# A change to a kernel

A Trainium2 kernel in raw Bass. Each change is traced through the code before it is run; then its result is given, and at the end why.

## The inputs

From the reference program:

~~~python
D_MODEL = 1024
BATCH = 1
SEQ = 512
DEPTH = 2
N_A = DEPTH // 2
N_B = DEPTH - N_A
N_HEADS = 16
HEAD_DIM = D_MODEL // N_HEADS
CONV_W = 31
FFN_DIM = 2816
FFN_CONV_W = 3
PLE_DIM = 256
Q_BLOCK = 128
LN_EPS = 1e-5
DN_ALPHA = (2.0 * DEPTH) ** 0.25
DN_BETA = (8.0 * DEPTH) ** -0.25
D_MIX = D_MODEL
GLA_HEADS = 4
GLA_DK = 64
GLA_DV = 128
GLA_WIDTH = GLA_HEADS * GLA_DV
GLA_KEY_WIDTH = GLA_HEADS * GLA_DK
GLA_GATE_RANK = 16
GLA_GATE_TEMP = 16.0
GLA_CHUNK = 64
MLA_HEADS = 4
MLA_NOPE = 128
MLA_ROPE = 64
MLA_QK = MLA_NOPE + MLA_ROPE
MLA_DV = 128
MLA_WIDTH = MLA_HEADS * MLA_DV
MLA_Q_RANK = 256
MLA_KV_RANK = 128
ROPE_THETA = 10000.0
EPS = 1e-6
IN_SPLITS = (GLA_KEY_WIDTH, GLA_KEY_WIDTH, GLA_WIDTH, GLA_GATE_RANK, GLA_WIDTH,
             MLA_Q_RANK, MLA_KV_RANK, MLA_ROPE, MLA_WIDTH)
D_IN = sum(IN_SPLITS)
_drawn_inputs = setup_inputs
def setup_inputs(seed=0):
    out = dict(first_inputs(seed))
    for name, value in second_inputs(seed + 1).items():
        if name != "x":
            out[name + "_2"] = value
    return out
def setup_inputs(seed=0):
    import zlib
    import numpy as np
    out = dict(_drawn_inputs(seed))
    spreads = {}
    factors = {'a_pw1_b': 4.223,
     'a_dw_b': 3.973,
     'a_ln_g': 7.214,
     'a_ln_b': 8.0,
     'ffn_conv_b': 6.864,
     'b_gla_gate_2': 8.0,
     'gla_norm_g_2': 4.676,
     'mla_q_norm_g_2': 8.0,
     'mla_kv_norm_g_2': 8.0,
     'q_head_g_2': 8.0,
     'k_head_g_2': 8.0}
    for name, (base, spread) in spreads.items():
        noise = np.random.default_rng([zlib.crc32(name.encode()), seed]).standard_normal(out[name].shape)
        drawn = base * np.exp(spread * noise) if base else spread * noise
        out[name] = __import__('jax').numpy.asarray(drawn.astype(out[name].dtype))
    for name, factor in factors.items():
        out[name] = (out[name] * factor).astype(out[name].dtype)
    return out
~~~

## The kernel

This version passes the check below. Parts that the changes do not touch are left out, as marked.

~~~python
from contextlib import ExitStack
import concourse.bass as bass
from concourse import mybir
ALU = mybir.AluOpType
ACT = mybir.ActivationFunctionType
AX = mybir.AxisListType
F32 = mybir.dt.float32
FR = mybir.dt.float32r
BF = mybir.dt.bfloat16
I32 = mybir.dt.int32
S = 512
D = 1024
KD = 8
# ... lines 14 to 16 left out
ALPHA = 4.0 ** 0.25
# ... lines 18 to 21 left out
LNEXP = 6
def grouped(mat, nk, cols, g):
    out = []
    for c0 in range(0, len(cols), g):
        out += [(mat, k, c) for k in range(nk) for c in cols[c0:c0 + g]]
    return out
# ... lines 28 to 32 left out
def weight_order():
    o = []
    def align():
        while len(o) % 4:
            o.append(None)
    for f in range(8):
        o.extend([("pw1", k, f) for k in range(KD)] + [("pw1", k, 8 + f) for k in range(KD)])
    o += grouped("pw2", KD, list(range(8)), 4)
    for layer in range(2):
        if layer == 1:
            o += grouped("wq", KD, list(range(8)), 4)
            o += grouped("wk", KD, list(range(8)), 4)
# ... lines 45 to 47 left out
            o += grouped("wo", KD, list(range(8)), 1)
        for f0 in range(0, 8, 4):
            o += grouped(f"pg{layer}", KD, list(range(f0, f0 + 4)), 4)
            o += grouped(f"pp{layer}", 2, list(range(f0, f0 + 4)), 1)
        o += ffn_order(layer)
        o += grouped(f"down{layer}", FT, list(range(8)), 1)
# ... lines 54 to 68 stand in the diff
def param_order():
    o = [("b1", 16), ("dww", 8 * TAPS), ("dwb", 8), ("lng", 8), ("lnb", 8), ("b2", 8)]
    for i in range(2):
        o += [(f"mixg{i}", 8), (f"mixb{i}", 8), (f"fcw{i}", 3 * FT), (f"fcb{i}", FT),
              (f"fg{i}", 8), (f"fb{i}", 8), (f"ng{i}", 8), (f"bgg{i}", 2), (f"glag{i}", 1),
              (f"mqg{i}", 2), (f"mkvg{i}", 1), (f"qgn{i}", 1), (f"qga{i}", 1), (f"qgb{i}", 1),
              (f"kgn{i}", 1), (f"kga{i}", 1), (f"kgb{i}", 1)]
    at, n = {}, 0
    for name, w in o:
        at[name] = n
        n += w
# ... lines 80 to 87 stand in the diff
        self.count = {}
    def put(self, eng, fn, *deps, inc=True, sem=None, by=1):
        sem = sem or eng
        tok = None
        if inc:
            self.count[sem] = self.count.get(sem, 0) + by
            tok = (sem, self.count[sem])
        self.items[eng].append((fn, flat(deps), sem if inc else None, by))
        return tok
    def last(self):
        return [(e, self.count[e]) for e in ("pe", "act", "dve", "pool") if e in self.count]
    def emit(self, eng, e, sems):
        seen = {}
        for fn, deps, sem, by in self.items[eng]:
            for s, v in deps:
                if seen.get(s, 0) < v:
# ... lines 104 to 122 left out
    def __init__(self, t, free=()):
        self.t = t
        self.free = list(free)
def build(nc, a, out):
# ... lines 127 to 131 left out
    def sb(stack, name, shape, dt=F32):
        return stack.enter_context(nc.sbuf_tensor(name, shape, dt))
    with ctx:
        bank = [Buf(ctx.enter_context(nc.psum_tensor(f"bank{i}", [128, 512], F32))) for i in range(8)]
        cst = sb(ctx, "cst", [128, NCONST])
        prm = sb(ctx, "prm", [128, npar])
        identb = sb(ctx, "identb", [128, 128], BF)
        msb = sb(ctx, "msb", [128, 128], BF)
        mml = sb(ctx, "mml", [128, 128], BF)
        acc_s = Buf(sb(ctx, "acc_s", [128, S]))
        acc_q = Buf(sb(ctx, "acc_q", [128, S]))
        X = sb(ctx, "X", [128, KD, S])
        XH = sb(ctx, "XH", [128, KD, S], FR)
        XL = sb(ctx, "XL", [128, KD, S], FR)
# ... lines 146 to 149 left out
        def C(name, rows=slice(0, 128)):
            o, n = CONST[name]
            return cst[rows, o:o + n]
        def P(name, j=0, rows=slice(0, 128)):
            return prm[rows, par[name] + j:par[name] + j + 1]
        def act(o, i, f, *deps, bias=None, scale=None, accum=None):
            kw = {}
            if bias is not None:
                kw["bias"] = bias
            if scale is not None:
                kw["scale"] = scale
            if accum is not None:
                kw["accum_out"] = accum
            return q.put("act", lambda e: e.activation(o, i, f, **kw), *deps)
        def stt(o, i0, s, i1, op0, op1, *deps):
            return q.put("dve", lambda e: e.scalar_tensor_tensor(out=o, in0=i0, scalar=s, in1=i1,
                                                                  op0=op0, op1=op1), *deps)
        def tt(o, i0, i1, op, *deps, eng="dve"):
            return q.put(eng, lambda e: e.tensor_tensor(o, i0, i1, op), *deps)
        def ts(o, i0, s1, s2, op0, op1, *deps, eng="dve"):
            if op1 is None:
                return q.put(eng, lambda e: e.tensor_scalar(o, i0, s1, None, op0), *deps)
            return q.put(eng, lambda e: e.tensor_scalar(o, i0, s1, s2, op0, op1), *deps)
        def cp(o, i, *deps, eng="dve"):
            return q.put(eng, lambda e: e.tensor_copy(o, i), *deps)
        def table(n):
            q.put("act", lambda e: e.add_instruction(mybir.InstLoadActFuncSet(
                name=nc.get_next_instruction_name(), engine=mybir.EngineType.Activation, act_func_set_id=n)), inc=False)
        def mm(o, l, r, start, stop, *deps, inc=False):
            return q.put("pe", lambda e: e.matmul(o, l, r, start=start, stop=stop, skip_group_check=True),
                         *deps, inc=inc)
        def dma(sem, o, i, *deps, eng="sp"):
            return q.put(eng, lambda e: e.dma_start(o, i), *deps, sem=sem, by=16)
        def split(h, l, x, *deps, hi="act"):
            if hi == "act":
                t = act(h, x, ACT.Copy, *deps)
            else:
                t = cp(h, x, *deps)
            return tt(l, x, h.bitcast(F32), ALU.subtract, t, *deps)
        t_c = dma("d_c", cst[:, :], a["consts"])
# ... lines 190 to 196 left out
        def make_unit(u):
            r, h, l = wraw[u % RAW], wh[u % SLOTS], wl[u % SLOTS]
            t1 = act(h.t[:, :], r.t[:, :], ACT.Copy, ready[("raw", u)], h.free)
            t2 = tt(l[:, :], r.t[:, :], h.t[:, :].bitcast(F32), ALU.subtract, t1, ready[("raw", u)], h.free)
# ... lines 201 to 210 left out
        def take(what, n=1):
            while order[state["pos"]] is None:
                skip()
            p = state["pos"]
# ... lines 215 to 219 left out
            state["pos"] += n
            s = u % SLOTS
            ends = state["pos"] % NU == 0
            return (wh[s].t[:, j * 128:(j + n) * 128], wl[s][:, j * 128:(j + n) * 128], ready[u], ends, wh[s])
        def skip():
            p = state["pos"]
            if p % NU == 0:
                ensure(p // NU)
# ... lines 228 to 233 stand in the diff
                xh, xl, dep = rhs(k)
                for c, b in zip(cols, banks):
                    h, l, wd, ends, slot = take((mat, k, c))
                    o = b.t[:, 0:n]
                    last = k == nk - 1
                    mm(o, h, xh, k == 0, False, wd, dep, b.free if k == 0 else None)
                    mm(o, h, xl, False, False)
                    t = mm(o, l, xh, False, last, inc=last or ends)
                    if ends:
# ... lines 243 to 248 stand in the diff
            got = [bank[(nb[0] + i) % pool] for i in range(n)]
            nb[0] += n
            return got
        def linear(mat, nk, cols, g, rhs, evac, pool=6):
            for c0 in range(0, len(cols), g):
                cc = cols[c0:c0 + g]
                bb = banks(len(cc), pool)
                for c, b, t in zip(cc, bb, group(mat, nk, cc, bb, rhs)):
                    b.free = [evac(c, b.t, t)]
        def token_major(mat, nk, c0, bb, lhs):
            toks = []
            for k in range(nk):
                h, l, wd, ends, slot = take((mat, k, c0), 4)
                xh, xl, dep = lhs(k)
                for i, b in enumerate(bb):
                    ts_ = slice(i * 128, (i + 1) * 128)
                    last = k == nk - 1
                    mm(b.t[:, :], xh[:, ts_], h, k == 0, False, wd, dep, b.free if k == 0 else None)
                    mm(b.t[:, :], xl[:, ts_], h, False, False)
                    t = mm(b.t[:, :], xh[:, ts_], l, False, last, inc=last or (ends and i == 3))
                    if last:
# ... lines 270 to 275 stand in the diff
                self.b = [Buf(sb(stack, f"{name}{i}", shape, dt), free) for i in range(n)]
                self.n = 0
            def get(self):
                self.n += 1
                return self.b[(self.n - 1) % len(self.b)]
        tmp = Ring(ctx, "tmp", 4, [128, S])
        sqr = Ring(ctx, "sqr", 2, [128, S])
        t_idb = act(identb[:, :], C("ident"), ACT.Copy, t_c)
        act(msb[:, :], C("msb"), ACT.Copy, t_c)
        act(mml[:, :], C("mml"), ACT.Copy, t_c)
        t_cb = [("act", q.count["act"])]
        class Stats:
            def __init__(self, centred=True, eng="dve"):
                self.c, self.eng, self.n = centred, eng, 0
                self.b = bank[6]
            def add(self, x, dep):
                if self.n == 0:
                    self.x0, self.d0 = x, dep
                    self.tq = act(acc_q.t[:, :], x, ACT.Square, dep, acc_q.free)
# ... lines 295 to 304 left out
            def rows(self):
# ... lines 306 to 311 left out
            def done(self, n, eps):
                m, v, r, nm = st[:, 0:4], st[:, 4:8], st[:, 8:12], st[:, 12:16]
# ... lines 314 to 322 left out
                tr = q.put("pool", lambda e: e.tensor_tensor(r, v, C("mhalf")[:, 0:4], ALU.pow), t1, t_c)
                da = tmp.get()
                idb = C("ident").unsqueeze(1).broadcast_to([128, 4, 128])
                t2 = tt(da.t[:, :].rearrange("p (j n) -> p j n", j=4), idb,
# ... lines 327 to 330 left out
                if self.c:
                    t3 = stt(nm, m, -1.0, r, ALU.mult, ALU.mult, tr)
                    db = tmp.get()
                    t4 = tt(db.t[:, :].rearrange("p (j n) -> p j n", j=4), idb,
# ... lines 335 to 339 left out
        def normalise(sx, src, dst, dh, dl, g, b, func=ACT.Identity, free=()):
# ... lines 341 to 353 left out
        xh = lambda f: XH[:, f, :]
        xl = lambda f: XL[:, f, :]
        ph = ExitStack()
# ... lines 357 to 533 left out
        s3, over = ffn(0, xt, q.last())
        xt = normalise(s3, xa, xa, xh, xl, "fg0", "fb0")
        ph = ExitStack()
        Q = sb(ph, "Q", [128, KD, S])
        K = sb(ph, "K", [128, KD, S])
        pair = {n: Ring(ph, n, 2, [128, S], FR, over) for n in ("qh", "ql", "kh", "kl")}
# ... lines 540 to 631 left out
        def sb_out(h, am, te):
            hp, r = h // 2, slice(64 * (h % 2), 64 * (h % 2) + 64)
            ob = bank[6 + hp % 2]
# ... lines 635 to 652 left out
        cur = sb_scores(0)
        so = sb_soft(0, *cur)
        prev = None
        for h in range(16):
            if h < 15:
                nxt = sb_scores(h + 1)
            if prev:
                to.append(sb_out(h - 1, *prev))
            zt = sb_sum(cur[0], so)
            if h < 15:
                so = sb_soft(h + 1, *nxt)
            prev = sb_exp(h, cur[0], zt)
            cur = nxt
        to.append(sb_out(15, *prev))
        to = to[1::2]
        s4 = Stats()
        def evac_wo(c, b, t):
            t = stt(xa(c), xa(c), ALPHA, b[:, :], ALU.mult, ALU.add, t)
            s4.add(xa(c), t)
            return t
        linear("wo", KD, list(range(8)), 1, lambda k: (xh(k), xl(k), to[k]), evac_wo)
        s4.done(D, 1e-5)
        over = q.last()
        ph.close()
        xt = normalise(s4, xa, xa, xh, xl, "mixg1", "mixb1", free=over)
        s5, over = ffn(1, xt, over)
        xt = normalise(s5, xa, xa, xh, xl, "fg1", "fb1")
# ... lines 680 to 708 stand in the diff
        gk = sb(ph, "gk", [128, 2, S])
        gv = sb(ph, "gv", [128, 4, S])
        gates = sb(ph, "gates", [128, 8, S])
        lab = sb(ph, "lab", [128, 2, S])
        eb = sb(ph, "eb", [128, 2, S])
        PT = sb(ph, "PT", [128, 4, S])
        ket = PT[:, 0:2, :].rearrange("p a (b n) -> p (a b) n", b=2)
        atm = [PT[:, 2 + i, :] for i in range(2)]
        stt_ = sb(ph, "states", [128, 2, 8, 128])
        cq = sb(ph, "cq", [128, 2, S])
        ckv = sb(ph, "ckv", [128, S])
        kpa = sb(ph, "kpa", [128, S])
# ... lines 721 to 745 stand in the diff
            s = Stats(centred=False)
            for f in range(KD):
                s.add(xa(f), xt[f])
            tprev = ("pe", q.count["pe"])
            s.done(D, 1e-6)
            ht = []
            for f in range(KD):
                u = tmp.get()
                t = stt(u.t[:, :], xa(f), P("ng" + L, f), bank[6].t[:, :], ALU.mult, ALU.mult, s.ta, u.free)
                t1 = split(xh(f), xl(f), u.t[:, :], t, tprev, xt[f])
                u.free = [t1]
                ht.append(t1)
            bank[6].free = [t]
            rh = lambda k: (xh(k), xl(k), ht[k])
            fl = over if layer == 0 else q.last()
            atf = [[q.put("dve", lambda e, i=i: e.memset(atm[i], 0.0), fl)] for i in range(2)]
            lrb = tmp.get()
            lr = lrb.t
            got = {}
            def to_sbuf(dst):
                def evac(c, b, t):
                    t = act(dst(c), b[:, :], ACT.Copy, t, fl)
                    got[c] = t
                    return t
                return evac
            def evac0(c, b, t):
                if c == 0:
                    act(kpa[0:64, :], b[0:64, :], ACT.Copy, t, fl)
                    t1 = act(kpa[64:128, :], b[0:64, :], ACT.Copy, t, fl)
                    t2 = cp(lr[64:80, :], b[64:80, :], t, t1, lrb.free)
                    for r0, r1 in ((0, 32), (32, 0), (64, 32), (96, 0)):
                        t2 = cp(kpb[r0:r0 + 32, :], b[r1:r1 + 32, :], t, t1, fl)
                    got[c] = [t1, t2]
                    return t2
# ... lines 780 to 796 stand in the diff
                u, v = tmp.get(), tmp.get()
                t = ts(u.t[:, :], b.t[:, :], P("bgg" + L, i), None, ALU.add, None, t, u.free)
                b.free = [t]
                t = stt(v.t[:, :], u.t[:, :], -1.0, u.t[:, :], ALU.mult, ALU.min, t, v.free)
                t = act(v.t[:, :], v.t[:, :], ACT.Exp, t)
                t = act(v.t[:, :], v.t[:, :], ACT.Ln, t, bias=1.0)
                t = stt(u.t[:, :], u.t[:, :], 0.0, v.t[:, :], ALU.min, ALU.subtract, t)
                v.free = [t]
                t = q.put("dve", lambda e, i=i, u=u: e.tensor_tensor_scan(
                    lab[:, i, :], C("scan"), u.t[:, :], 0.0, ALU.mult, ALU.add), t, fl)
# ... lines 807 to 813 stand in the diff
                t = act(u.t[:, :], lab[:, i, :], ACT.Exp, tb[i], u.free, scale=-0.0625)
                lc = lab[:, i, :].rearrange("p (c n) -> p c n", c=8)
                bl = lc[:, :, 63:64].broadcast_to([128, 8, 64])
                t2 = tt(v.t[:, :].rearrange("p (c n) -> p c n", c=8), bl, lc, ALU.subtract, tb[i], v.free)
                t2 = act(v.t[:, :], v.t[:, :], ACT.Exp, t2, scale=0.0625)
# ... lines 819 to 824 stand in the diff
                    t3 = q.put("pe", lambda e, o=o, x=x: e.transpose(o, x, C("ident")), t2, b.free, inc=j == 3)
                v.free = [t3]
# ... lines 827 to 861 stand in the diff
                for p in range(4):
                    c = slice(p * 128, (p + 1) * 128)
                    t = mm(b.t[:, c], gk[r, i, c], gq[r, i, c], True, True, tki[i], tqd[i],
                           b.free if p == 0 else None, inc=p == 3)
                ta_ = []
                for p in range(4):
                    c = slice(p * 128, (p + 1) * 128)
# ... lines 869 to 884 stand in the diff
                rs.free = [t]
# ... lines 886 to 910 stand in the diff
                t = act(kraw[c], b[:, :], ACT.Copy, t, tla)
# ... lines 912 to 924 stand in the diff
                t2 = stt(v.t[:, :], xb_, gb, sinT[:, :], ALU.mult, ALU.mult, deps, v.free)
                t3 = tt(dst, u.t[:, :], v.t[:, :], ALU.add, t1, t2, free)
                u.free = [t3]
                v.free = [t3]
# ... lines 929 to 985 stand in the diff
                xn[c] = t
# ... lines 987 to 993 stand in the diff
        sems = {n: ctx.enter_context(nc.semaphore("s_" + n)) for n in names}
        block = ctx.enter_context(nc.Block())
        @block.sync
        def _(e):
            q.emit("sp", e, sems)
            e.wait_ge(sems["d_o"], q.count["d_o"])
        @block.tensor
        def _(e):
            q.emit("pe", e, sems)
        @block.scalar
        def _(e):
            q.emit("act", e, sems)
        @block.vector
        def _(e):
            q.emit("dve", e, sems)
        @block.gpsimd
        def _(e):
            q.emit("pool", e, sems)
def lay_out(x):
# ... lines 1013 to 1016 left out
    for i in range(2):
# ... lines 1018 to 1024 left out
        gq, gk, gv, lr, gg, cq, ck, kp, mg = (w[:, a:b] for a, b in zip(edges, edges[1:]))
# ... lines 1026 to 1038 left out
    at, npar = param_order()
    pr = np.zeros((128, npar), np.float32)
    def put(name, v):
        v = v.reshape(-1, 128).T
        pr[:, at[name]:at[name] + v.shape[1]] = v
# ... lines 1044 to 1068 left out
    return {"wstream": ws, "params": pr, "xt": turn(f["x"][0], KD),
            "pt": np.stack([turn(f["p"][i, 0], 2) for i in range(2)]),
            "pos": np.ascontiguousarray(f["positions_2"]), "wgu": np.ascontiguousarray(f["w_gla_gate_up_2"])}
def constants():
    import numpy as np
    c = np.zeros((128, NCONST), np.float32)
    def put(name, v):
        o, n = CONST[name]
        c[:, o:o + n] = v
    i, j = np.meshgrid(np.arange(128), np.arange(128), indexing="ij")
    put("ident", i == j)
    put("ones", 1.0)
    put("tri", np.where(i >= j, -1.0, 0.0))
    put("msb", np.where(i >= j, NEG, 0.0))
    put("mml", np.where(j > i, NEG, 0.0))
    put("mgl", (i <= j) & (i // 64 == j // 64))
    put("scan", np.arange(512)[None, :] % 64 != 0)
    p = np.arange(128)[:, None]
    put("invf", np.float32(10000.0) ** (-(2.0 * (p % 32)).astype(np.float32) / np.float32(64)))
    put("sgn", np.where(p % 64 < 32, -1.0, 1.0))
# ... lines 1089 to 1094 stand in the diff
    import concourse.bacc as _bacc
    from concourse import mybir as _mybir
    from concourse.bass_utils import run_bass_kernel_spmd as _run
    nc = _bacc.Bacc("TRN2", target_bir_lowering=False, num_devices=1)
    arrays = lay_out(inputs)
    arrays["consts"] = constants()
# ... lines 1101 to 1109 left out
~~~

## The check

Each version is built for the chip and then run in the instruction-level simulator with its race detector on. The run must end, and the outputs must be finite and agree with the reference within bounds. A version can fail by a data race, a semaphore race, a deadlock, NaN or inf, wrong values, a read of memory that it has not written, or a refusal by the build. The simulator fills memory that was never written with NaN and refuses most reads of bytes that still belong to an earlier tile.

## Change 1, to the kernel above

~~~diff
--- before.py
+++ after.py
@@ -54,15 +54,15 @@
     for layer in range(2):
         align()
         o += grouped(f"in{layer}", KD, list(range(4)), 4)
-        o += grouped(f"in{layer}", KD, list(range(4, 8)), 4)
+        o += grouped(f"in{layer}", KD, list(range(12, 20)), 4)
         align()
         o += [(f"in{layer}", k, 8 + c) for k in range(KD) for c in range(4)]
-        o += grouped(f"in{layer}", KD, list(range(12, 20)), 1)
-        o += grouped(f"uq{layer}", 2, list(range(8)), 1)
-        o += grouped(f"ukv{layer}", 1, list(range(4)), 1)
+        o += grouped(f"in{layer}", KD, list(range(4, 8)), 4)
+        o += grouped(f"uq{layer}", 2, [4, 5, 6, 7, 0, 1, 2, 3], 4)
+        o += grouped(f"ukv{layer}", 1, list(range(4)), 4)
         align()
         o += [(f"ukv{layer}", 0, 4 + c) for c in range(4)]
-        o += grouped(f"out{layer}", KD, list(range(8)), 1)
+        o += grouped(f"out{layer}", KD, list(range(8)), 4)
     while len(o) % NU:
         o.append(None)
     return o
@@ -80,8 +80,8 @@
     return at, n
 CONST = {"ident": (0, 128), "ones": (128, 128), "tri": (256, 128), "msb": (384, 128), "mml": (512, 128),
          "mgl": (640, 128), "scan": (768, 512), "invf": (1280, 1), "sgn": (1281, 1), "mhalf": (1282, 8),
-         "one": (1290, 1), "epsr": (1291, 1)}
-NCONST = 1292
+         "one": (1290, 1), "epsr": (1291, 1), "lnsc": (1292, 1)}
+NCONST = 1293
 class Queue:
     def __init__(self):
         self.items = {e: [] for e in ("pe", "act", "dve", "pool", "sp")}
@@ -228,6 +228,18 @@
             state["pos"] += 1
             if state["pos"] % NU == 0:
                 wh[(p // NU) % SLOTS].free = [("pe", q.count["pe"])]
+        chains = []
+        def step():
+            if chains:
+                c = chains.pop(0)
+                try:
+                    next(c)
+                    chains.append(c)
+                except StopIteration:
+                    pass
+        def drain():
+            while chains:
+                step()
         def group(mat, nk, cols, banks, rhs, n=S):
             toks = []
             for k in range(nk):
@@ -243,6 +255,8 @@
                         slot.free = [t]
                     if last:
                         toks.append(t)
+                if (k + 1) * len(cols) % 4 == 0:
+                    step()
             return toks
         nb = [0]
         def banks(n, pool=6):
@@ -270,6 +284,7 @@
                         toks.append(t)
                 if ends:
                     slot.free = [t]
+                step()
             return toks
         class Ring:
             def __init__(self, stack, name, n, shape, dt=F32, free=()):
@@ -680,29 +695,37 @@
         ph = ExitStack()
         cosT = sb(ph, "cosT", [128, S])
         sinT = sb(ph, "sinT", [128, S])
-        ang, rr, kk = tmp.get(), tmp.get(), tmp.get()
-        posi = rr.t[:, :].bitcast(I32)
-        t = dma("d_pos", posi, a["pos"].partition_broadcast(128), rr.free)
-        t = cp(ang.t[:, :], posi, t, ang.free)
-        rr.free = [t]
-        t = ts(ang.t[:, :], ang.t[:, :], C("invf"), None, ALU.mult, None, t)
-        MAGIC = 12582912.0
-        TP1, TP2, TP3 = 6.28125, 0.0019340515136718750, 1.2556659146679e-06
-        for dst, quarter, shift in ((sinT, 0.0, 0.0), (cosT, 0.25, 1.5707963267948966)):
-            t1 = ts(kk.t[:, :], ang.t[:, :], 0.15915494309189535, quarter, ALU.mult, ALU.add, t, kk.free)
-            t1 = ts(kk.t[:, :], kk.t[:, :], MAGIC, None, ALU.add, None, t1)
-            t1 = ts(kk.t[:, :], kk.t[:, :], -MAGIC, None, ALU.add, None, t1)
-            t1 = stt(rr.t[:, :], kk.t[:, :], -TP1, ang.t[:, :], ALU.mult, ALU.add, t1, rr.free)
-            t1 = stt(rr.t[:, :], kk.t[:, :], -TP2, rr.t[:, :], ALU.mult, ALU.add, t1)
-            t1 = stt(rr.t[:, :], kk.t[:, :], -TP3, rr.t[:, :], ALU.mult, ALU.add, t1)
-            if shift:
-                t1 = ts(rr.t[:, :], rr.t[:, :], shift, None, ALU.add, None, t1)
-            t1 = ts(rr.t[:, :], rr.t[:, :], 3.1415925, -3.1415925, ALU.min, ALU.max, t1)
-            t2 = act(dst[:, :], rr.t[:, :], ACT.Sin, t1, over)
+        t_rope = []
+        def rope_tables():
+            ang, rr, kk = sqr.get(), acc_s, acc_q
+            posi = rr.t[:, :].bitcast(I32)
+            t = dma("d_pos", posi, a["pos"].partition_broadcast(128), rr.free)
+            yield
+            yield
+            t = cp(ang.t[:, :], posi, t, ang.free)
+            t = ts(ang.t[:, :], ang.t[:, :], C("invf"), None, ALU.mult, None, t)
+            magic = 12582912.0
+            p1, p2, p3 = 6.28125, 0.0019340515136718750, 1.2556659146679e-06
+            for dst, quarter, shift in ((sinT, 0.0, 0.0), (cosT, 0.25, 1.5707963267948966)):
+                t1 = ts(kk.t[:, :], ang.t[:, :], 0.15915494309189535, quarter, ALU.mult, ALU.add, t, kk.free)
+                t1 = ts(kk.t[:, :], kk.t[:, :], magic, None, ALU.add, None, t1)
+                yield
+                t1 = ts(kk.t[:, :], kk.t[:, :], -magic, None, ALU.add, None, t1)
+                t1 = stt(rr.t[:, :], kk.t[:, :], -p1, ang.t[:, :], ALU.mult, ALU.add, t1)
+                yield
+                t1 = stt(rr.t[:, :], kk.t[:, :], -p2, rr.t[:, :], ALU.mult, ALU.add, t1)
+                t1 = stt(rr.t[:, :], kk.t[:, :], -p3, rr.t[:, :], ALU.mult, ALU.add, t1)
+                yield
+                if shift:
+                    t1 = ts(rr.t[:, :], rr.t[:, :], shift, None, ALU.add, None, t1)
+                t1 = ts(rr.t[:, :], rr.t[:, :], 3.1415925, -3.1415925, ALU.min, ALU.max, t1)
+                t = t2 = act(dst[:, :], rr.t[:, :], ACT.Sin, t1, over)
+                kk.free = [t1]
+                yield
             rr.free = [t2]
-            kk.free = [t1]
-        t_rope = ts(sinT[:, :], sinT[:, :], C("sgn"), None, ALU.mult, None, t2)
-        ang.free = [t_rope]
+            t1 = ts(sinT[:, :], sinT[:, :], C("sgn"), None, ALU.mult, None, t2)
+            ang.free = [t1]
+            t_rope.append(t1)
         R128 = slice(0, 128)
         wgu = sb(ph, "wgu", [128, 256])
         gq = sb(ph, "gq", [128, 2, S])
@@ -721,25 +744,21 @@
         kpb = sb(ph, "kpb", [128, S])
         cqh, cql, ckh, ckl = XH[:, 4:6, :], XL[:, 4:6, :], XH[:, 6, :], XL[:, 6, :]
         qr, kr = eb, kpb
+        rn = [0]
         rmq = Ring(ph, "rmq", 2, [128, S], free=over)
-        qn = sb(ph, "qn", [128, S])
-        kn = sb(ph, "kn", [128, S])
-        qrh = sb(ph, "qrh", [128, S])
-        krh = sb(ph, "krh", [128, S])
+        krh = sb(ph, "krh", [128, 2, S])
         sm = sb(ph, "sm", [128, 64])
-        def rms_rows(pairs, n, gdeps=()):
-            b = bank[7]
-            for i, (x, rows, dep) in enumerate(pairs):
-                s = sqr.get()
-                t = act(s.t[rows, :], x, ACT.Square, dep, s.free)
-                t = mm(b.t[:, :], C("ones", rows), s.t[rows, :], i == 0, i == len(pairs) - 1, t,
-                       b.free if i == 0 else None, inc=True)
-                s.free = [t]
+        def rms_rows(parts, n, scaled=False):
+            b = bank[6 + rn[0] % 2]
+            rn[0] += 1
+            for i, (x, rows, dep) in enumerate(parts):
+                t = mm(b.t[:, :], C("ones", rows), x, i == 0, i == len(parts) - 1, dep,
+                       b.free if i == 0 else None, inc=i == len(parts) - 1)
             r = rmq.get()
-            t = act(r.t[:, :], b.t[:, :], ACT.Ln, t, r.free, t_c, scale=1.0 / n, bias=C("epsr"))
-            b.free = [t]
-            t = act(r.t[:, :], r.t[:, :], ACT.Exp, t, scale=-0.5)
-            return r, t
+            t1 = act(r.t[:, :], b.t[:, :], ACT.Ln, t, r.free, t_c, scale=1.0 / n, bias=C("epsr"))
+            b.free = [t1]
+            t2 = act(r.t[:, :], r.t[:, :], ACT.Exp, t1, t_c, scale=-0.5, bias=C("lnsc") if scaled else None)
+            return r, t2, t
         for layer in range(2):
             L = str(layer)
             t_wgu = dma(f"d_g{layer}", wgu[64:80, :], a["wgu"][layer], over if layer == 0 else q.last())
@@ -780,17 +799,18 @@
                 dst = ckv[:, :] if c == 1 else cq[:, c - 2, :]
                 return to_sbuf(lambda c: dst)(c, b, t)
             linear("in" + L, KD, [0, 1, 2, 3], 4, rh, evac0)
-            linear("in" + L, KD, [4, 5, 6, 7], 4, rh,
-                   to_sbuf(lambda c: gq[:, c - 4, :] if c < 6 else gk[:, c - 6, :]))
-            bb = banks(4)
-            tgv = []
-            for i, t in enumerate(token_major("in" + L, KD, 8, bb, rh)):
-                t = act(gv[:, i, :], bb[i].t[:, :], ACT.Copy, t, fl)
-                bb[i].free = [t]
-                tgv.append(t)
-            tb, teb = [None, None], [None, None]
-            for i in range(2):
-                b, = banks(1)
+            def evac_gate(c, b, t):
+                t = act(gates[:, c - 12, :], b[:, :], ACT.Silu, t, fl)
+                got[c] = t
+                return t
+            if layer == 0:
+                chains.append(rope_tables())
+            linear("in" + L, KD, list(range(12, 20)), 4, rh, evac_gate)
+            drain()
+            table(LNEXP)
+            tb, teb, tcn = [None, None], [None, None], {}
+            def forget(i):
+                b = bank[6 + i]
                 t = mm(b.t[:, :], wgu[64:80, i * 128:(i + 1) * 128], lr[64:80, :], True, True, got[0], t_wgu,
                        b.free, inc=True)
                 lrb.free = [t]
@@ -807,7 +827,40 @@
                 u.free = [t]
                 tb[i] = t
                 teb[i] = act(eb[:, i, :], lab[:, i, :], ACT.Exp, t, fl, scale=0.0625)
-            tqd, tki, tke = [None] * 2, [None] * 2, [None] * 2
+                yield
+            def low_rank():
+                sq = [sqr.get(), sqr.get()]
+                ps = [act(sq[k].t[:, :], cq[:, k, :], ACT.Square, got[2 + k], sq[k].free) for k in range(2)]
+                yield
+                rs, t, tm = rms_rows([(sq[k].t[:, :], R128, ps[k]) for k in range(2)], 256)
+                sq[0].free = sq[1].free = [tm]
+                yield
+                for k in range(2):
+                    t1 = tcn[k] = stt(cq[:, k, :], cq[:, k, :], P("mqg" + L, k), rs.t[:, :], ALU.mult, ALU.mult, t)
+                rs.free = [t1]
+                sq = sqr.get()
+                t = act(sq.t[:, :], ckv[:, :], ACT.Square, got[1], sq.free)
+                yield
+                rs, t, tm = rms_rows([(sq.t[:, :], R128, t)], 128)
+                sq.free = [tm]
+                yield
+                tcn[2] = stt(ckv[:, :], ckv[:, :], P("mkvg" + L), rs.t[:, :], ALU.mult, ALU.mult, t)
+                rs.free = [tcn[2]]
+            chains.append(forget(0))
+            chains.append(forget(1))
+            chains.append(low_rank())
+            bb = banks(4)
+            tgv = []
+            for i, t in enumerate(token_major("in" + L, KD, 8, bb, rh)):
+                t = act(gv[:, i, :], bb[i].t[:, :], ACT.Copy, t, fl)
+                bb[i].free = [t]
+                tgv.append(t)
+            linear("in" + L, KD, [4, 5, 6, 7], 4, rh,
+                   to_sbuf(lambda c: gq[:, c - 4, :] if c < 6 else gk[:, c - 6, :]))
+            drain()
+            tx_free = ("pe", q.count["pe"])
+            mt = {}
+            tqd, tki, tke, vb = [None] * 2, [None] * 2, [None] * 2, [None] * 2
             for i in range(2):
                 tqd[i] = stt(gq[:, i, :], gq[:, i, :], 0.125, eb[:, i, :], ALU.mult, ALU.mult, got[4 + i], teb[i])
                 u, v = tmp.get(), tmp.get()
@@ -819,6 +872,10 @@
                 t2 = tt(v.t[:, :], v.t[:, :], gk[:, i, :], ALU.mult, t2, got[6 + i])
                 tki[i] = tt(gk[:, i, :], gk[:, i, :], u.t[:, :], ALU.mult, t, t2)
                 u.free = [tki[i]]
+                vb[i] = (v, t2)
+            ob, oa = {}, {}
+            def gla_turn(i):
+                v, t2 = vb[i]
                 b, = banks(1)
                 for j in range(4):
                     o, x = b.t[:, j * 128:(j + 1) * 128], v.t[:, j * 128:(j + 1) * 128]
@@ -827,35 +884,7 @@
                 t4 = cp(ket[:, :, i * 128:(i + 1) * 128], b.t[:, :].rearrange("p (j n) -> p j n", j=4), t3, fl)
                 b.free = [t4]
                 tke[i] = t4
-            tst = [[None] * 8 for _ in range(2)]
-            for i in range(2):
-                tst[i][0] = q.put("pool", lambda e, i=i: e.memset(stt_[:, i, 0, :], 0.0), fl)
-                for n in range(7):
-                    if n % 4 == 0:
-                        be, bo = banks(2)
-                        for m in range(n, min(n + 4, 7)):
-                            r = slice(64 * (m % 2), 64 * (m % 2) + 64)
-                            b, c = (be, bo)[m % 2], (m % 4) // 2 * 256
-                            t = mm(b.t[:, c:c + 256], ket[r, m // 2, i * 128:(i + 1) * 128],
-                                   gv[r, m // 2, i * 256:(i + 1) * 256], True, True, tke[i], tgv, b.free, inc=True)
-                    b, c = (be, bo)[n % 2], (n % 4) // 2 * 256
-                    o = b.t[:, c:c + 256]
-                    for hh in range(2):
-                        rr_ = slice(64 * hh, 64 * hh + 64)
-                        t2 = stt(stt_[rr_, i, n + 1, :], stt_[rr_, i, n, :], eb[rr_, i, 64 * n + 63:64 * n + 64],
-                                 o[rr_, 128 * hh:128 * hh + 128], ALU.mult, ALU.add, t, tst[i][n], teb[i], fl)
-                        if hh == 0:
-                            t1 = t2
-                    b.free = [t2]
-                    tst[i][n + 1] = [t1, t2]
-            def evac_gate(c, b, t):
-                t = act(gates[:, c - 12, :], b[:, :], ACT.Silu, t, fl)
-                got[c] = t
-                return t
-            linear("in" + L, KD, list(range(12, 20)), 1, rh, evac_gate)
-            tx_free = ("pe", q.count["pe"])
-            mt = {}
-            for h in range(4):
+            def gla_scores(h):
                 i, r = h // 2, slice(64 * (h % 2), 64 * (h % 2) + 64)
                 at = atm[h % 2]
                 b, = banks(1)
@@ -869,16 +898,25 @@
                     ta_.append(q.put("dve", lambda e, at=at, b=b, c=c: e.copy_predicated(
                         at[:, c], C("mgl").bitcast(I32), b.t[:, c]), t, atf[h % 2]))
                 b.free = [ta_[-1]]
+                oa[h] = ta_
+            def gla_out(h):
+                i, r = h // 2, slice(64 * (h % 2), 64 * (h % 2) + 64)
+                at = atm[h % 2]
                 b, = banks(1)
                 for p in range(4):
                     c = slice(p * 128, (p + 1) * 128)
-                    mm(b.t[:, c], gv[:, p, h * 128:(h + 1) * 128], at[:, c], p == 0, False, ta_, tgv,
+                    mm(b.t[:, c], gv[:, p, h * 128:(h + 1) * 128], at[:, c], p == 0, False, oa[h], tgv,
                        b.free if p == 0 else None)
                 for n in range(8):
                     c = slice(n * 64, n * 64 + 64)
                     t = mm(b.t[:, c], stt_[r, i, n, :], gq[r, i, c], False, n == 7, tst[i], inc=n == 7)
                 atf[h % 2] = [t]
-                rs, t1 = rms_rows([(b.t[:, :], R128, t)], 128)
+                sq = sqr.get()
+                ob[h] = (b, sq, act(sq.t[:, :], b.t[:, :], ACT.Square, t, sq.free))
+            def gla_norm(h):
+                b, sq, t = ob[h]
+                rs, t1, tm = rms_rows([(sq.t[:, :], R128, t)], 128)
+                sq.free = [tm]
                 u = tmp.get()
                 t = stt(u.t[:, :], b.t[:, :], P("glag" + L), rs.t[:, :], ALU.mult, ALU.mult, t1, u.free)
                 b.free = [t]
@@ -886,25 +924,67 @@
                 t = tt(u.t[:, :], u.t[:, :], gates[:, h, :], ALU.mult, t, got[12 + h])
                 mt[h] = split(xh(h), xl(h), u.t[:, :], t, tx_free)
                 u.free = [mt[h]]
-            rs, t = rms_rows([(cq[:, 0, :], R128, got[2]), (cq[:, 1, :], R128, got[3])], 256)
-            tcq = []
-            for k in range(2):
-                t1 = stt(cq[:, k, :], cq[:, k, :], P("mqg" + L, k), rs.t[:, :], ALU.mult, ALU.mult, t)
-                tcq.append(split(cqh[:, k, :], cql[:, k, :], cq[:, k, :], t1, tx_free))
-            rs.free = [t1]
-            rs, t = rms_rows([(ckv[:, :], R128, got[1])], 128)
-            t1 = stt(ckv[:, :], ckv[:, :], P("mkvg" + L), rs.t[:, :], ALU.mult, ALU.mult, t)
-            rs.free = [t1]
-            tck = split(ckh, ckl, ckv[:, :], t1, tx_free)
-            tla = q.last()
+            tst = [[None] * 8 for _ in range(2)]
+            ub = {}
+            def gla_updates(i, n0):
+                pair = banks(2)
+                for m in range(n0, min(n0 + 4, 7)):
+                    r = slice(64 * (m % 2), 64 * (m % 2) + 64)
+                    b, c = pair[m % 2], (m % 4) // 2 * 256
+                    t = mm(b.t[:, c:c + 256], ket[r, m // 2, i * 128:(i + 1) * 128],
+                           gv[r, m // 2, i * 256:(i + 1) * 256], True, True, tke[i], tgv, b.free, inc=True)
+                    ub[i, m] = (b, b.t[:, c:c + 256])
+                for m in range(n0, min(n0 + 4, 7)):
+                    ub[i, m] += (t,)
+            def gla_states(n0):
+                for n in range(n0, min(n0 + 4, 7)):
+                    for i in range(2):
+                        b, o, t = ub[i, n]
+                        for hh in range(2):
+                            rr_ = slice(64 * hh, 64 * hh + 64)
+                            t2 = stt(stt_[rr_, i, n + 1, :], stt_[rr_, i, n, :], eb[rr_, i, 64 * n + 63:64 * n + 64],
+                                     o[rr_, 128 * hh:128 * hh + 128], ALU.mult, ALU.add, t, tst[i][n], teb[i], fl)
+                            if hh == 0:
+                                t1 = t2
+                        b.free = [t2]
+                        tst[i][n + 1] = [t1, t2]
+            for i in range(2):
+                tst[i][0] = q.put("pool", lambda e, i=i: e.memset(stt_[:, i, 0, :], 0.0), fl)
+            gla_turn(0)
+            gla_turn(1)
+            gla_scores(0)
+            gla_updates(0, 0)
+            gla_updates(1, 0)
+            gla_scores(1)
+            gla_states(0)
+            gla_updates(0, 4)
+            gla_updates(1, 4)
+            gla_states(4)
+            tcq = [split(cqh[:, k, :], cql[:, k, :], cq[:, k, :], tcn[k], tx_free) for k in range(2)]
+            tck = split(ckh, ckl, ckv[:, :], tcn[2], tx_free)
+            gla_out(0)
+            gla_scores(2)
+            gla_out(1)
+            gla_norm(0)
+            gla_scores(3)
+            gla_out(2)
+            gla_norm(1)
+            gla_out(3)
+            tla = [("pe", q.count["pe"]), ("dve", q.count["dve"]), ("act", q.count["act"])]
             qraw = [gq[:, 0, :], gq[:, 1, :], gk[:, 0, :], gk[:, 1, :]]
-            ra, rb = cq, eb
+            rb = eb
             def evac_q(c, b, t):
                 dst = qraw[c] if c < 4 else (lab[:, c - 4, :] if c < 6 else rb[:, c - 6, :])
                 t = act(dst, b[:, :], ACT.Copy, t, tla)
                 got[("q", c)] = t
                 return t
-            linear("uq" + L, 2, list(range(8)), 1, lambda k: (cqh[:, k, :], cql[:, k, :], tcq[k]), evac_q)
+            def last_norms():
+                gla_norm(2)
+                yield
+                gla_norm(3)
+                yield
+            chains.append(last_norms())
+            linear("uq" + L, 2, [4, 5, 6, 7, 0, 1, 2, 3], 4, lambda k: (cqh[:, k, :], cql[:, k, :], tcq[k]), evac_q)
             kraw = [stt_[:, 0, 0:4, :], stt_[:, 0, 4:8, :], stt_[:, 1, 0:4, :], stt_[:, 1, 4:8, :]]
             kraw = [x.rearrange("p c n -> p (c n)") for x in kraw]
             def evac_k(c, b, t):
@@ -912,13 +992,7 @@
                 got[("k", c)] = t
                 return t
             rk = lambda k: (ckh, ckl, tck)
-            linear("ukv" + L, 1, list(range(4)), 1, rk, evac_k)
-            bb = banks(4)
-            tmv = []
-            for i, t in enumerate(token_major("ukv" + L, 1, 4, bb, rk)):
-                t = act(gv[:, i, :], bb[i].t[:, :], ACT.Copy, t, tla)
-                bb[i].free = [t]
-                tmv.append(t)
+            linear("ukv" + L, 1, list(range(4)), 4, rk, evac_k)
             def rope(dst, xa_, xb_, ga, gb, deps, free):
                 u, v = tmp.get(), tmp.get()
                 t1 = stt(u.t[:, :], xa_, ga, cosT[:, :], ALU.mult, ALU.mult, deps, u.free, t_rope)
@@ -929,57 +1003,92 @@
                 return t3
             tkr = rope(kr[:, :], kpa[:, :], kpb[:, :], P("kga" + L), P("kgb" + L), got[0], fl)
             tqr = [rope(qr[:, i, :], lab[:, i, :], rb[:, i, :], P("qga" + L), P("qgb" + L),
-                        [got[("q", 4 + i)], got[("q", 6 + i)]], fl) for i in range(2)]
-            SC = 192 ** -0.5
-            hfree = fl
+                        [got[("q", 4 + i)], got[("q", 6 + i)]], tla) for i in range(2)]
+            tsk = tt(kpa[:, :], kpa[:, :], kpa[:, :], ALU.mult, tkr)
+            tsq = [tt(lab[:, i, :], lab[:, i, :], lab[:, i, :], ALU.mult, tqr[i]) for i in range(2)]
+            tqk = [[] for _ in range(4)]
+            def norm_square(h, key):
+                raw = kraw[h] if key else qraw[h]
+                sq = sqr.get()
+                return raw, sq, tt(sq.t[:, :], raw, raw, ALU.mult, got[("k" if key else "q", h)], sq.free)
+            def norm_head(h, key, raw, sq, t):
+                r = slice(64 * (h % 2), 64 * (h % 2) + 64)
+                side = (kpa[r, :], r, tsk) if key else (lab[r, h // 2, :], r, tsq[h // 2])
+                rs, t, tm = rms_rows([(sq.t[:, :], R128, t), side], 192, scaled=not key)
+                sq.free = [tm]
+                t1 = stt(raw, raw, P(("kgn" if key else "qgn") + L), rs.t[:, :], ALU.mult, ALU.mult, t)
+                if key:
+                    t2 = tt(krh[r, h // 2, :], kr[r, :], rs.t[r, :], ALU.mult, t, tkr, fl)
+                else:
+                    t2 = tt(qr[r, h // 2, :], qr[r, h // 2, :], rs.t[r, :], ALU.mult, t, tqr[h // 2])
+                rs.free = [t2]
+                tqk[h] += [t1, t2]
+            def norms():
+                prev = None
+                for h in range(4):
+                    for key in (False, True):
+                        cur = (h, key) + norm_square(h, key)
+                        if prev:
+                            norm_head(*prev)
+                        prev = cur
+                norm_head(*prev)
+            bb = banks(4)
+            tmv = []
+            for i, t in enumerate(token_major("ukv" + L, 1, 4, bb, rk)):
+                t = act(gv[:, i, :], bb[i].t[:, :], ACT.Copy, t, tla)
+                bb[i].free = [t]
+                tmv.append(t)
+            drain()
+            norms()
             ptf = tla
-            for h in range(4):
+            items = [(h, qb) for h in range(4) for qb in range(4)]
+            pp, tpt = {}, [[] for _ in range(4)]
+            def att_scores(j):
+                h, qb = items[j]
                 r = slice(64 * (h % 2), 64 * (h % 2) + 64)
-                rs, t = rms_rows([(qraw[h], R128, got[("q", h)]), (lab[r, h // 2, :], r, got[("q", 4 + h // 2)])], 192)
-                t1 = stt(qn[:, :], qraw[h], P("qgn" + L), rs.t[:, :], ALU.mult, ALU.mult, t, hfree)
-                t2 = tt(qrh[r, :], qr[r, h // 2, :], rs.t[r, :], ALU.mult, t, tqr, hfree)
-                rs.free = [t2]
-                rs, t = rms_rows([(kraw[h], R128, got[("k", h)]), (kpa[0:64, :], slice(0, 64), got[0])], 192)
-                t3 = stt(kn[:, :], kraw[h], P("kgn" + L), rs.t[:, :], ALU.mult, ALU.mult, t, hfree)
-                t4 = tt(krh[r, :], kr[r, :], rs.t[r, :], ALU.mult, t, tkr, hfree)
-                rs.free = [t4]
-                tqk = [t1, t2, t3, t4]
-                tpt = []
-                for qb in range(4):
-                    n = 128 * (qb + 1)
-                    qs = slice(qb * 128, qb * 128 + 128)
-                    b, = banks(1)
-                    mm(b.t[:, 0:n], qn[:, qs], kn[:, 0:n], True, False, tqk, b.free)
-                    mm(b.t[:, 0:n], qrh[r, qs], krh[r, 0:n], False, False)
-                    t = mm(b.t[:, qs], identb[:, :], mml[:, :], False, True, t_cb, inc=True)
-                    j = 4 * ((4 * h + qb) % 4)
-                    mx, nm, sumr, rc = (sm[:, j + i_ * 16:j + i_ * 16 + 1] for i_ in range(4))
-                    t = q.put("dve", lambda e, mx=mx, b=b, n=n: e.reduce_max(mx, b.t[:, 0:n], AX.X), t, fl)
-                    t = ts(nm, mx, -SC, None, ALU.mult, None, t)
-                    p = tmp.get()
-                    t = act(p.t[:, 0:n], b.t[:, 0:n], ACT.Exp, t, p.free, bias=nm, scale=SC, accum=sumr)
-                    b.free = [t]
-                    t = q.put("dve", lambda e, rc=rc, sumr=sumr: e.reciprocal(rc, sumr), t)
-                    t = ts(p.t[:, 0:n], p.t[:, 0:n], rc, None, ALU.mult, None, t)
-                    b, = banks(1)
-                    for kb in range(qb + 1):
-                        o, x = b.t[:, kb * 128:(kb + 1) * 128], p.t[:, kb * 128:(kb + 1) * 128]
-                        t1 = q.put("pe", lambda e, o=o, x=x: e.transpose(o, x, C("ident")), t, b.free, inc=kb == qb)
-                    p.free = [t1]
-                    t = act(PT[:, 0:qb + 1, qs], b.t[:, 0:n].rearrange("p (k n) -> p k n", n=128), ACT.Copy, t1, ptf)
-                    b.free = [t]
-                    tpt.append(t)
-                hfree = [("pe", q.count["pe"])]
+                n, qs = 128 * (qb + 1), slice(qb * 128, qb * 128 + 128)
                 b, = banks(1)
+                mm(b.t[:, 0:n], qraw[h][:, qs], kraw[h][:, 0:n], True, False, tqk[h], b.free)
+                mm(b.t[:, 0:n], qr[r, h // 2, qs], krh[r, h // 2, 0:n], False, False)
+                t = mm(b.t[:, qs], identb[:, :], mml[:, :], False, True, t_cb, inc=True)
+                c = 3 * j
+                nm, sumr, rc = (sm[:, c + i_:c + i_ + 1] for i_ in range(3))
+                t = q.put("dve", lambda e: e.reduce_max(nm, b.t[:, 0:n], AX.X, negate=True), t, fl)
+                p = tmp.get()
+                t = act(p.t[:, 0:n], b.t[:, 0:n], ACT.Exp, t, p.free, bias=nm, accum=sumr)
+                b.free = [t]
+                t = q.put("dve", lambda e: e.reciprocal(rc, sumr), t)
+                pp[j] = (p, ts(p.t[:, 0:n], p.t[:, 0:n], rc, None, ALU.mult, None, t))
+            def att_turn(j):
+                h, qb = items[j]
+                n, qs = 128 * (qb + 1), slice(qb * 128, qb * 128 + 128)
+                p, t = pp[j]
+                b, = banks(1)
+                for kb in range(qb + 1):
+                    o, x = b.t[:, kb * 128:(kb + 1) * 128], p.t[:, kb * 128:(kb + 1) * 128]
+                    t1 = q.put("pe", lambda e, o=o, x=x: e.transpose(o, x, C("ident")), t, b.free, inc=kb == qb)
+                p.free = [t1]
+                t = act(PT[:, 0:qb + 1, qs], b.t[:, 0:n].rearrange("p (k n) -> p k n", n=128), ACT.Copy, t1, ptf)
+                b.free = [t]
+                tpt[h].append(t)
+            def att_out(h):
+                b = bank[6 + h % 2]
                 for kb in range(4):
                     t = mm(b.t[:, kb * 128:S], gv[:, kb, h * 128:(h + 1) * 128], PT[:, kb, kb * 128:S], kb == 0, kb == 3,
-                           tpt, tmv, b.free if kb == 0 else None, inc=kb == 3)
-                ptf = [t]
+                           tpt[h], tmv, b.free if kb == 0 else None, inc=kb == 3)
                 u = tmp.get()
-                t = tt(u.t[:, :], b.t[:, :], gates[:, 4 + h, :], ALU.mult, t, got[16 + h], u.free)
-                b.free = [t]
-                mt[4 + h] = split(xh(4 + h), xl(4 + h), u.t[:, :], t, tx_free)
+                tu = tt(u.t[:, :], b.t[:, :], gates[:, 4 + h, :], ALU.mult, t, got[16 + h], u.free)
+                b.free = [tu]
+                mt[4 + h] = split(xh(4 + h), xl(4 + h), u.t[:, :], tu, ("pe", q.count["pe"]))
                 u.free = [mt[4 + h]]
+                return [t]
+            for j in range(16 + 3):
+                if j < 16:
+                    att_scores(j)
+                if j >= 6 and j % 4 == 2:
+                    ptf = att_out((j - 6) // 4)
+                if 2 <= j < 18:
+                    att_turn(j - 2)
             xn = [None] * KD
             def evac_out(c, b, t):
                 t = tt(xa(c), xa(c), b[:, :], ALU.add, t)
@@ -987,7 +1096,7 @@
                 if layer == 1:
                     dma("d_o", a["o"][:, c * S:(c + 1) * S], xa(c), t)
                 return t
-            linear("out" + L, KD, list(range(8)), 1, lambda k: (xh(k), xl(k), mt[k]), evac_out)
+            linear("out" + L, KD, list(range(8)), 4, lambda k: (xh(k), xl(k), mt[k]), evac_out)
             xt = xn
         ph.close()
         names = sorted({s for s in q.count})
@@ -1089,6 +1198,7 @@
     put("mhalf", -0.5)
     put("one", 1.0)
     put("epsr", 1e-6)
+    put("lnsc", -0.5 * np.log(192.0))
     return c
 def kernel(**inputs):
     import numpy as _np
~~~

### Trace

**1. Hunks in order.**
- `weight_order`: new order and grouping for in, uq, ukv and out.
- `CONST`: column `lnsc` at 1292, with NCONST 1293.
- `chains`/`step`/`drain`: generators advanced from `group` and `token_major`.
- Rope tables: now a generator on one `sqr` slot, `acc_s` and `acc_q`.
- Buffers: `qn`, `kn`, `qrh` removed; `krh` becomes [128,2,S].
- `rms_rows`: takes squares already made, and alternates banks 6 and 7.
- Gates are projected earlier; `forget` and `low_rank` run as chains.
- GLA is split into turn, scores, updates, states, out and norm.
- MLA norms are done in place. Attention is pipelined over 16 items. `out` is grouped by 4.

**2. Weight order.** Code takes in 0–3, in 12–19 by 4, token-major 8–11, in 4–7, uq [4..7,0..3], ukv 0–3, token-major ukv 4–7, then out by 4. The list has the same sequence. Every block is a multiple of 4, so each `take(..., 4)` stays on its four-column boundary. Closed.

**3. `step` inside an accumulation.** Can a chain's matmul disturb an open group? Chains write only `bank[6 + i]` or `bank[6 + rn[0] % 2]`; groups use banks 0–5. The Trainium skill's PSUM page says `first_mm` clears bits only in its own bank. `slot.free = [t]` is set before `step()`. Closed.

**4. Rope tables.** `rr.free = [t2]` is now outside the `for`. May the cosine pass overwrite `rr` while Sin reads it? The line `t = t2 = act(dst[:, :], rr.t[:, :], ACT.Sin, t1, over)` makes the next pass's first `ts(kk...)` wait for that activation, and the writes of `rr` follow from it. `kk.free = [t1]` also holds. The DMA into `posi` waits `rr.free`, and `cp` waits the DMA.
There are 10 yields against 16 steps in the gate projection, then `drain()`, so `t_rope` is filled before `rope` uses it. Nothing else takes `sqr` meanwhile. The Stats lines that set `acc_s.free` and `acc_q.free` are left out; the printed `acc_q.free` wait shows that acc_q is managed as a Buf.

**5. `forget`.** `lrb` holds a tmp slot, say 0. forget(0) takes 1 and 2; forget(1) takes 3 and 0. Before that `get`, `lrb.free = [t]` names forget(1)'s matmul, and `v.free` is waited on. Gate evacuation takes no tmp, and the tables now use `sqr`. `got[0]` covers both the ACT and the DVE copies. Bank 6 is freed by the last `stt` over `ht`. Closed.

**6. `low_rank`.** Steps run forget(0), forget(1), low_rank, the two forget endings, then low_rank again. The two squares occupy both `sqr` slots and are freed with `tm`, the last (incremented) matmul, before the third `get`. `rs.free` is set each time. `drain()` follows before `tcn` is used.

**7. GLA bank rotation, relative to the first turn.** Turns take 0, 1; scores(0) 2; updates 3, 4 and 5, 0; scores(1) 1. `gla_states(0)` then frees 3, 4, 5, 0. Second updates take 2, 3 and 4, 5, freed by `gla_states(4)`.
out(0) takes 0, scores(2) 1, out(1) 2; norm(0) frees 0. scores(3) takes 3, out(2) 4; norm(1) frees 2; out(3) takes 5.
Is a held bank handed out early? The first uq group takes 0, 1, 2, 3, all released. Its two k trips call `step` twice, issuing norm(2) and norm(3), which set the `free` of banks 4 and 5. The second uq group takes 4, 5, 0, 1 only afterwards. It closes with no slack.

**8. GLA rings and data.** sqr: out(0) A, out(1) B, norm(0) frees A, out(2) A, norm(1) frees B, out(3) B, then the chain norms. tmp: the two held `v` buffers are released in both turns before gla_norm(0) takes a slot. `atm`: scores(2) follows out(0), and scores(3) follows out(1), so `atf` is current.
Updates collect the last matmul's token for all members before any DVE read, so PE is not writing a bank while DVE reads it. `tst` is complete before out(0).

**9. Late norms against `tla`.** `tla` is taken before norm(2) and norm(3), and uq evacuation overwrites gq, gk, lab and eb. Those norms read only PSUM, sqr, rs and gates, and write xh(2), xh(3) after `tx_free`. All GLA readers of the reused buffers precede `tla`. Pool's memset is ordered through `tst`. Closed.

**10. In-place MLA norms.** lab is squared after `tqr[i]`, kpa after `tkr`. kpa was filled on both halves, so `kpa[r, :]` is valid for odd heads. qr aliases rb, but `rope` writes dst only after both products.
norm_square/norm_head alternate the two sqr slots, with the older freed before its reuse. Raw is overwritten after the matmul and exponentials that depend on its square. `tqk[h]` holds the q and k tokens. The writes of both krh halves are queued before att_scores(0). Two-input DVE operands start on the same partition `r`.

**11. Scaling.** exp(-0.5·ln(mean+eps) - 0.5·ln 192) multiplies q by 192^-0.5. `nope` and `rope` parts both use that rs; k is unscaled. Softmax then drops SC and uses a negated maximum as bias. This is equivalent; the mask merely becomes stronger. Whether `reduce_max` accepts `negate=True` rests on the builder; nothing printed contradicts it.

**12. Attention pipeline.** p0..p3 take tmp slots 0..3; turn(0) is issued at j=2, so p4 at slot 0 is safe. At j=6, p6 takes slot 2 (freed at j=4) and att_out(0) takes slot 3 (p3, freed at j=5). p7 takes slot 0, freed by turn(4) at j=6. At j=10, p10 takes the released slot 3 and att_out(1) takes slot 0, freed by turn(7) at j=9.
At the end, turn(15) runs at j=17 and att_out(3) at j=18. att_out(h) at j=4h+6 comes before turn(4h+4), which waits the new `ptf`. sm columns reach 47 of 64. Closures are per call, so names bind correctly.

**13. XH reuse.** `xh(4+h)` overlaps cqh and ckh; the split waits the current PE count, past all uq and ukv matmuls, and `tu` on DVE. Layer 1 takes `fl = q.last()` for the reused gq, gk, gv, gates, cq, ckv, kpa and kpb. Dependencies always name earlier puts, so the printed queues form no cycle.

**14. Weighing.** SBUF shrinks. The riskiest new access is out(2)'s bank 4 being reused by the second uq group; the two `step()` calls in the first group close it. What remains is the unseen Stats lines and the `negate` operand. The forecast is a pass.

Verdict before the run: it passes the check (chance of passing: 82 in 100).

### Result

The version passed the check.

## Why change 1 passed

A near version failed with a data race:

~~~text
RaceCondition: Single-core race (core 0)
WRITE(PT) without proper synchronization with prior op READ(PT) which is PE instruction #6599, but this WRITE is only synchronized with PE instructions through #6598.
Prior Instruction I-7995 :  PE Matmult wait:S[s_act]>=1074 out=[dt.float32@bank6_set:[[512, 128], [1, 512]]] in=[dt.float32@PT_set:[[2048, 128], [1, 512]], dt.float32@gv_set:[[2048, 128], [1, 128]]] start_tensor_calc=True stop_tensor_calc=False tile_size=(128, 128) tile_position=(0, 0) 
[cut]
~~~

From that version to this one:

~~~diff
--- before.py
+++ after.py
@@ -1086,10 +1086,8 @@
                 if j < 16:
                     att_scores(j)
+                if j >= 6 and j % 4 == 2:
+                    ptf = att_out((j - 6) // 4)
                 if 2 <= j < 18:
                     att_turn(j - 2)
-                if j >= 5 and (j - 5) % 4 == 1 or j == 18:
-                    h = (j - 5) // 4
-                    if len(tpt[h]) == 4 and 4 + h not in mt:
-                        ptf = att_out(h)
             xn = [None] * KD
             def evac_out(c, b, t):
~~~

The order in which the kernel writes and reads `PT` decides it. All four heads share `PT`, and `att_turn` copies transposed probabilities into it, waiting on `t1` and `ptf`. At j = 6, 10 and 14 the passing version runs `ptf = att_out((j - 6) // 4)` before `att_turn(j - 2)`. The first turn of head h+1, item 4h+4, therefore waits on the last matmul of head h before it overwrites `PT`.

The near version called `att_turn(j - 2)` first. Turn 4 was then queued with the old `ptf`, which is `tla` for head 0, and `att_out(0)` followed. Its ACT copy waited for its own transpose and for `tla`, and for no matmul of `att_out(0)`. The message fits: the PT write is synchronized with PE through #6598, likely that turn's last transpose, while #6599 reads 512 columns of `PT` and 128 of `gv` and writes bank6, with start true and stop false. That is the kb = 0 matmul of an even head, likely head 0; the printed part of the message does not show the writing instruction or name the head.

The deciding rule comes from the message and the code: a write needs a wait covering every earlier reader on another engine. The Trainium skill agrees that engines run in parallel and are ordered only through semaphores.

The trace in hindsight. The forecast was right. Step 12 decided it: "att_out(h) at j=4h+6 comes before turn(4h+4), which waits the new `ptf`". Its slot and column counts hold on recount.

Step 9 is false in "read only PSUM, sqr, rs and gates": `gla_norm` also reads `P("glag" + L)`, its own `u`, and `C("ones", rows)` through `rms_rows`. None is written by the uq evacuation, so that step's closure stands.

Step 14 ranked bank 4 as riskiest; the near version failed at `PT`.

Step 4 rested partly on left-out Stats lines, and step 11 left `negate=True` to the builder. The pass settles both for the build and simulator; a chip run is not run.

To carry over. When a software pipeline shares one buffer between heads, check that the call which reads the old head is issued, and its token assigned, before the next head's first write takes its dependencies.
